# A change to a kernel

A Trainium2 kernel in Tile for eight cores. Each change is traced through the code before it is run; then its result is given, and at the end why.

## The inputs

From the reference program:

~~~python
D_MODEL = 1024
BATCH = 1
SEQ = 1024
DEPTH = 1
GRID_W = 64
CTX_LEN = 256
D_MIX = D_MODEL
SSD_WIDTH = D_MIX // 2
SSD_HEADDIM = 64
SSD_HEADS = SSD_WIDTH // SSD_HEADDIM
SSD_GROUPS = 2
HEADS_PER_GROUP = SSD_HEADS // SSD_GROUPS
SSD_STATE = 128
SSD_CONV = 3
SSD_CHUNK = 128
XBC_WIDTH = SSD_WIDTH + 2 * SSD_GROUPS * SSD_STATE
FNET_WIDTH = D_MIX // 4
FNET_GROUPS = 4
FNET_GDIM = FNET_WIDTH // FNET_GROUPS
POOL_WINDOWS = (2, 4, 8, 16)
POOL_WIDTH = D_MIX // 4
POOL_GDIM = POOL_WIDTH // len(POOL_WINDOWS)
D_FF = 256 * ((8 * D_MODEL // 3 + 255) // 256)
FFN_CONV = 3
OFF_Z = 0
OFF_XBC = OFF_Z + SSD_WIDTH
OFF_DT = OFF_XBC + XBC_WIDTH
OFF_FNET = OFF_DT + 2 * SSD_HEADS
OFF_POOL = OFF_FNET + FNET_WIDTH
N_IN = OFF_POOL + POOL_WIDTH
ALPHA = (2.0 * DEPTH) ** 0.25
BETA = (8.0 * DEPTH) ** -0.25
EPS = 1e-6
kernel_name = "hybrid_ssd_fourier_pool_convffn_prefix"
~~~

The reference program's inputs, by name, type and shape, before any split over the cores:

~~~text
x: bfloat16 [1, 1024, 1024]
c: bfloat16 [1, 1024]
ctx: bfloat16 [1, 256, 1024]
c_ctx: bfloat16 [1024]
w_ada: bfloat16 [1, 1024, 6144]
b_ada: bfloat16 [1, 6144]
w_in: bfloat16 [1, 1024, 2064]
ssd_conv_w: bfloat16 [1, 3, 1024]
ssd_conv_b: bfloat16 [1, 1024]
ssd_dt_bias: bfloat16 [1, 2, 8]
ssd_a_log: bfloat16 [1, 2, 8]
ssd_d: bfloat16 [1, 8]
ssd_norm_w: bfloat16 [1, 512]
fnet_w: bfloat16 [1, 4, 64, 64]
pool_w: bfloat16 [1, 4, 64, 64]
pool_scale: bfloat16 [1, 256]
w_out: bfloat16 [1, 1024, 1024]
ln1_g: bfloat16 [1, 1024]
ln1_b: bfloat16 [1, 1024]
ffn_w_up: bfloat16 [1, 1024, 5632]
ffn_conv_w: bfloat16 [1, 3, 3, 5632]
ffn_conv_b: bfloat16 [1, 5632]
ffn_w_down: bfloat16 [1, 2816, 1024]
ln2_g: bfloat16 [1, 1024]
ln2_b: bfloat16 [1, 1024]
~~~

## The kernel

This version passes the check below. Parts that the changes do not touch are left out, as marked.

~~~python
import numpy as np
import ml_dtypes
import concourse.bass as bass
from concourse import mybir
from concourse.kernels.custom_comms import mesh
from concourse.libnrt import ArmIdentity
from concourse.replica_groups import get_dma_mask_from_physical
F32 = mybir.dt.float32
BF = mybir.dt.bfloat16
ACT = mybir.ActivationFunctionType
ALU = mybir.AluOpType
G8 = [list(range(8))]
ALPHA = 2.0 ** 0.25
EPS = 1e-6
def input_shard_spec():
    r = ("core_a", "core_b", "hbm")
    return {
        "x": (None, r, None),
        "ctx": (None, r, None),
        "ssd_dt_bias": (None, None, r),
        "ssd_a_log": (None, None, r),
        "ssd_d": (None, r),
        "fnet_w": (None, ("core_a", "core_b"), None, "hbm"),
        "pool_w": (None, ("core_a", "core_b"), None, "hbm"),
        "pool_scale": (None, r),
    }
# ... lines 27 to 30 left out
    m_gt = (t > s).astype(np.float64)
    m_lt = (t < s).astype(np.float64)
# ... lines 33 to 39 left out
    ec = np.zeros((128, 8, 2, 128))
# ... lines 41 to 51 left out
    band = np.zeros((8, 128, 5, 128))
# ... lines 53 to 69 left out
def kernel(tc, ins, outs):
    nc = tc.nc
    out = outs[0]
    A = {k: v[:] for k, v in ins.items()}
    cst_np, ec_np, c64_np, band_np = _tables()
    cst_d = nc.inline_tensor(cst_np, name="cst_tab")
    ec_d = nc.inline_tensor(ec_np, name="ec_tab")
    c64_d = nc.inline_tensor(c64_np, name="c64_tab")
    band_d = nc.inline_tensor(band_np, name="band_tab")
    pid = nc.partition_id()
# ... lines 80 to 82 left out
    V = nc.vector
    PE = nc.tensor
    P = nc.gpsimd
    from contextlib import ExitStack
    with ExitStack() as es:
# ... lines 88 to 90 left out
        psm = es.enter_context(tc.psum_pool(name="psm", bufs=2))
        pac = es.enter_context(tc.psum_pool(name="pac", bufs=1))
        EN = mybir.EngineType
        es.enter_context(tc.manual_schedule(engines={EN.PE, EN.Activation, EN.DVE, EN.SP}))
        def T(name, shape, dt=BF, tag=None):
            return pool.tile(shape, dt, name=name, tag=tag or name)
        def MM(shape, dt=F32):
            return pmm.tile(shape, dt, name="mm", tag="mm")
        def SM(shape, dt=F32):
            return psm.tile(shape, dt, name="sm", tag="sm")
# ... lines 101 to 105 left out
        sb = T("sb_", [32, 128])
        s2 = T("s2", [128, 128])
        cst = T("cst", [128, 1056])
        wada = T("wada", [128, 8, 768])
        nh = T("nh", [128, 4], F32)
        epsc = T("epsc", [128, 1], F32)
        for t_, v_ in ((s1, 0.0), (sb, 0.0), (s2, 0.0), (nh, -0.5), (epsc, EPS)):
# ... lines 113 to 123 left out
        m_gt, m_lt = cst[:, 128:256], cst[:, 256:384]
# ... lines 125 to 129 left out
        winB = [T("winB%d" % i, [128, 8, n]) for i, n in enumerate((64, 64))]
        wdt = T("wdt", [128, 8, 2])
        wxA = T("wxA", [128, 8, 192])
        wxB = T("wxB", [128, 8, 128])
        wxd = T("wxd", [128, 2, 8, 2])
        wc = T("wc", [128, 8, 96])
        gx = T("gx", [64, 56, 64])
        w16 = T("w16", [128, 8, 2, 8])
# ... lines 138 to 154 left out
        CW = (128, 128, 96)
# ... lines 156 to 170 left out
        ec = T("ec", [128, 8, 2, 128])
        band = T("band", [128, 5, 128])
        q.dma_start(out=c64[:].rearrange("p a b c -> p (a b c)"), in_=c64_d[:, :])
        wout = T("wout", [128, 8, 1024])
        wo = A["w_out"][0]
        q.dma_start(out=plw[64:128, :], in_=A["pool_w"][0, 0])
        q.dma_start(out=pls[64:128, :], in_=A["pool_scale"].to_broadcast([64, 32]))
        r3 = T("r3", [66, 3, 32])
        for dy in range(3):
            for h in range(2):
                q.dma_start(out=r3[33 * h:33 * h + 33, dy, :],
                            in_=fw[dy, :, bass.ds(pid * 352 + h * 2816, 352)].rearrange("x (b c) -> x b c", c=32))
        wup = T("wup", [128, 8, 704])
        lnb = T("lnb", [128, 2, 1024])
        lnc = T("lnc", [128, 2, 1024])
        wu = A["ffn_w_up"][0].rearrange("(k p) c -> p k c", p=128)
        wd = A["ffn_w_down"][0].rearrange("(r c) n -> c r n", c=352)
        def rpow(mv, e):
            p = mv.shape[0]
            P.tensor_scalar(mv[:, 3:4], mv[:, 1:2], e, None, ALU.add)
            return P.tensor_tensor(mv[:, 3:4], mv[:, 3:4], nh[0:p, 0:1], ALU.pow).ins
        def aggr(name, st, p, e):
            mv = wk.tile([p, 4], F32, name=name + "mv", tag="lnmv")
            V.bn_aggr(mv[:, 0:2], st[:].rearrange("p a b -> p (a b)"))
            return mv, rpow(mv, e)
        def bstat(name, p):
            return wk.tile([p, 2, 6], F32, name=name + "st", tag="lnst")
        AG = "R p f -> S p R f"
        fl = lambda a: a.rearrange("p k t -> p (k t)")
        def gather(parts, stream):
            with tc.collective(replica_groups=G8, shared_outs=[o for o, _, _ in parts], sems=len(parts), stream=stream) as cc:
                incs = [cc.remote_dma_broadcast_einops(o, i, remote_sem=cc.sems[n], repeat=pat) for n, (o, i, pat) in enumerate(parts)]
                for n, (o, i, pat) in enumerate(parts):
                    cc.wait_inc(cc.sems[n], incs[n], acquire=[o])
        def warm(n):
            t_ = MM([128, 512])
            for _ in range(n):
                PE.matmul(t_[:], lhsT=ident, rhs=xn[:, 0:512], start=True, stop=True)
        EP1 = EPS / (ALPHA * ALPHA)
        hsx = T("hsx", [128, 8, 128])
        hsc = T("hsc", [128, 8, 32])
        hTx = [T("hT%d" % i, [128, 8, 4, 128]) for i in range(2)]
        hcc = T("hcc", [128, 8, 8, 32])
        xn = T("xn", [128, 1024])
# ... lines 215 to 218 left out
        ucB = T("ucB", [32, 258])
        for t_, n in ((ux, 1026), (u2, 1026), (ucx, 258), (ucB, 258)):
            P.memset(t_[:, 0:1], 0.0)
            P.memset(t_[:, n - 1:n], 0.0)
        nc.scalar.preload_act_table_set("silu_and_others")
        pt = SM([128, 32], BF)
        PE.transpose(pt[:], s1[:], ident[0:32, 0:32])
        cs = T("cs", [128, 2, 8])
# ... lines 227 to 233 left out
        mc, icx = aggr("lc", stc, 32, EPS)
        pa = SM([128, 2, 2])
        for j in range(2):
            for k in range(8):
                PE.matmul(pa[:, j], lhsT=wada[:, k, j * 128:j * 128 + 128], rhs=cs[:, :, k], start=k == 0, stop=k == 7)
        ptb = SM([128, 32], BF)
        PE.transpose(ptb[:], sb[:], ident[0:32, 0:32])
        for h in range(2):
# ... lines 242 to 244 left out
        V.tensor_copy(s1t[:], ptb[:, 0:8])
        V.tensor_tensor(msrc[:], pa[:], s1t[:, 0:2].unsqueeze(2).to_broadcast([128, 2, 2]), ALU.add)
        mal = T("mal", [128, 8, 4], F32)
        with tc.issue_after(ix):
            gather([(mal[:], msrc[:].rearrange("p a b -> p (a b)"), AG)], "ada")
        mv_ = mal[:].rearrange("p r (j v) -> p (r j) v", v=2)
        px = SM([128, 8, 128], BF)
        for k in range(8):
            PE.transpose(px[:, k], xn[:, k * 128:k * 128 + 128], ident)
        warm(2)
        V.tensor_copy(hsx[:, 0:4], px[:, 0:4])
        act(hsx[:, 4:8], px[:, 4:8], ACT.Copy)
        V.tensor_scalar(cn[:], ct[:], mc[:, 0:1], mc[:, 3:4], ALU.subtract, ALU.mult)
        pc = SM([128, 8, 32], BF)
        for k in range(8):
            PE.transpose(pc[:, k], cn[:, k * 128:k * 128 + 128], ident[0:32, 0:32])
        act(hsc[:], pc[:], ACT.Copy)
        with tc.issue_after(icx):
            gather([(hTx[i][:].rearrange("p r k t -> p r (k t)"), fl(hsx[:, 4 * i:4 * i + 4]), AG) for i in range(2)]
                   + [(hcc[:], hsc[:], "R p k t -> S p k R t")], "h")
        warm(8)
        def hx(h, k):
            return hTx[k // 4][:, 4 * h:4 * h + 4, k % 4, :]
        hcf = hcc[:].rearrange("p k r t -> p k (r t)")
        sc1 = T("sc1", [128, 8, 2], F32)
        V.tensor_scalar(sc1[:], mv_[:, 8:16], 1.0, None, ALU.add)
        shb = T("shb", [128, 8, 2])
        WA = ((0, 64), (64, 128), (128, 192))
        WB = ((0, 64), (64, 128))
        for k in range(8):
            for i in (2, 0, 1):
                a, b = WA[i]
                V.tensor_scalar(wxA[:, k, a:b], winA[i][:, k], sc1[:, k, 0:1], None, ALU.mult)
        V.tensor_copy(shb[:], mv_[:, 0:8])
        for k in range(8):
            act(wc[:, k, 0:64], winA[0][:, k], ACT.Copy, scale=sc1[:, k, 1:2])
            act(wc[:, k, 64:96], winA[2][:, k, 0:32], ACT.Copy, scale=sc1[:, k, 1:2])
        fp = T("fp", [128, 1024])
        def mmk(ps, i, h, ks):
            for k in ks:
                if i == 1:
                    for g in range(2):
                        PE.matmul(ps[64 * g:64 * g + 64], lhsT=wxA[:, k, 128:192], rhs=hx(g, k), start=k == 0, stop=k == 7)
                else:
                    PE.matmul(ps[:], lhsT=wxA[:, k, 0:128] if i == 0 else wxB[:, k], rhs=hx(h, k), start=k == 0, stop=k == 7)
        def pbias(ps, i):
            parts = {0: [(winA[0], 0, 64), (winA[1], 64, 128)], 1: [(winA[2], 0, 64), (winA[2], 64, 128)], 3: [(winB[0], 0, 64), (winB[1], 64, 128)]}[i]
            for w_, a, b in parts:
                for k in range(8):
                    PE.matmul(ps[a:b], lhsT=w_[:, k], rhs=shb[:, k], start=k == 0, stop=k == 7)
        bu = T("bu", [128, 6, 2], F32)
        blocks = [(1, 0, MM([128, 512]))] + [(0, h, MM([128, 512])) for h in range(2)]
        for i, h, ps in blocks:
            mmk(ps, i, h, range(4))
        pbA = SM([128, 2, 2])
        for i in range(2):
            pbias(pbA[:, i], i)
        V.tensor_copy(bu[:, 0:2], pbA[:])
        V.tensor_copy(s2[64:65, 64:128], s2[64:65, 0:64])
        col = T("col", [128, 128], F32)
        colb = T("colb", [128, 16])
        dg1 = T("dg1", [64, 6, 64])
        for n, (i, h, ps) in enumerate(blocks):
            mmk(ps, i, h, range(4, 8))
            if n == 0:
                for g in range(2):
                    act(u2[:, 1 + 512 * g:513 + 512 * g], ps[64 * g:64 * g + 64], ACT.Identity, bias=bu[64 * g:64 * g + 64, 1, 0:1])
                ps2 = SM([128, 128], BF)
                PE.transpose(ps2[:], s2[:], ident)
                V.tensor_copy(col[:], ps2[:])
                V.tensor_copy(colb[:], ps2[:, 0:16])
                V.tensor_tensor(dg1[:], ident[0:64, 0:64].unsqueeze(1).to_broadcast([64, 6, 64]), colb[0:64, 0:6].unsqueeze(2).to_broadcast([64, 6, 64]), ALU.mult)
            else:
                V.tensor_scalar(ux[:, 1 + 512 * h:513 + 512 * h], ps[:], bu[:, 0, 0:1], None, ALU.add)
        V.tensor_copy(wdt[:], w16[:, :, :, bass.ds(V.partition_id(), 1)].rearrange("p k d h -> p k (d h)"))
        for v in range(2):
            V.tensor_tensor(wxd[:, v], wdt[:], sc1[:, :, v:v + 1].to_broadcast([128, 8, 2]), ALU.mult)
        snd = T("snd", [64, 1280])
        ps = MM([128, 512])
        for tp in range(3):
            for g in range(2):
                PE.matmul(ps[64 * g:64 * g + 64], lhsT=dg1[:, 3 + tp], rhs=u2[:, 512 * g + tp:512 * g + tp + 512], start=tp == 0, stop=tp == 2)
        for g in range(2):
            act(snd[:, 512 * g:512 * g + 512], ps[64 * g:64 * g + 64], ACT.Silu, bias=col[64 * g:64 * g + 64, 64:65])
        pcb = MM([32, 256])
        for k in range(8):
            PE.matmul(pcb[:], lhsT=wc[:, k, 64:96], rhs=hcf[:, k], start=k == 0, stop=k == 7)
        act(ucB[:, 1:257], pcb[:], ACT.Identity, bias=bu[0:32, 1, 1:2])
        ps = MM([32, 256])
        for tp in range(3):
            PE.matmul(ps[:], lhsT=dg1[0:32, 3 + tp, 0:32], rhs=ucB[:, tp:tp + 256], start=tp == 0, stop=tp == 2)
        act(snd[0:32, 1024:1280], ps[:], ACT.Silu, bias=col[0:32, 64:65])
        nc.scalar.preload_act_table_set("natural_log_exp_and_others")
        BT = T("BT", [128, 1280])
        CT = T("CT", [128, 1024])
        pa_of = {ArmIdentity(k, n=128).logical: ArmIdentity(k, n=128).pa for k in range(128)}
        with tc.collective(replica_groups=G8, shared_outs=[BT[:], CT[:]], sems=2, stream="grp") as cc:
            for arm in tc.SwitchCoreId([EN.Pool], n=128):
                rank = arm.logical % 8
                chip = [pa_of[arm.logical - rank + r] for r in range(8)]
                r0 = 4 * (rank // 4)
                po_ = 32 * (rank - r0)
                for r in range(r0, r0 + 4):
                    m_ = get_dma_mask_from_physical(chip[rank].phys, chip[r].phys)
                    for n, (o, i) in enumerate(((BT[po_:po_ + 32], snd[0:32]), (CT[po_:po_ + 32], snd[32:64, 0:1024]))):
                        cc.remote_dma(o, i, remote_sem=cc.sems[n], pid=chip[r].pnc, routing_id=chip[r].rid, dma_engine_mask=m_)
                cnt = sum(get_dma_mask_from_physical(chip[r].phys, chip[rank].phys).bit_count() for r in range(r0, r0 + 4))
                for n, o in enumerate((BT, CT)):
                    cc.wait_inc(cc.sems[n], cnt, acquire=[o[:]])
        pa2 = SM([128, 4])
        for j in range(4):
            for k in range(8):
                PE.matmul(pa2[:, j:j + 1], lhsT=wada[:, k, 256 + j * 128:384 + j * 128], rhs=cs[:, 0, k:k + 1], start=k == 0, stop=k == 7)
        ms2 = T("ms2", [128, 4], F32)
        V.tensor_tensor(ms2[:], pa2[:], s1t[:, 2:6], ALU.add)
        ma2 = T("ma2", [128, 8, 4], F32)
        gather([(ma2[:], ms2[:], AG)], "ada")
        m2v = ma2[:].rearrange("p r j -> p (r j)")
        pcx = MM([64, 256])
        for k in range(8):
            PE.matmul(pcx[:], lhsT=wc[:, k, 0:64], rhs=hcf[:, k], start=k == 0, stop=k == 7)
        act(ucx[:, 1:257], pcx[:], ACT.Identity, bias=bu[0:64, 0, 1:2])
        ea = T("ea", [128, 2], F32)
        act(ea[:], sc4[:, 2:4], ACT.Exp)
        pdt = SM([128, 10, 2])
        for c in list(range(2, 10)) + [0, 1]:
            for k in range(8):
                l = hcf[:, k, 128 * c:128 * c + 128] if c < 2 else hTx[k // 4][:, c - 2, k % 4, :]
                PE.matmul(pdt[:, c], lhsT=l, rhs=wxd[:, 1 if c < 2 else 0, k], start=k == 0, stop=k == 7)
        pbB = SM([128, 4, 2])
        for v in range(2):
            for k in range(8):
                PE.matmul(pbB[:, 2 + v], lhsT=shb[:, k, v:v + 1].to_broadcast([128, 128]), rhs=wdt[:, k], start=k == 0, stop=k == 7)
        pbias(pbB[:, 1], 3)
        V.tensor_copy(bu[:, 3:6], pbB[:, 1:4])
        V.tensor_tensor(bu[:, 4:6], bu[:, 4:6], sc4[:, 0:2].unsqueeze(1).to_broadcast([128, 2, 2]), ALU.add)
        dv = T("dv", [128, 10, 2], F32)
        V.tensor_tensor(dv[:, 0:2], pdt[:, 0:2], bu[:, 5:6].to_broadcast([128, 2, 2]), ALU.add)
        V.tensor_tensor(dv[:, 2:10], pdt[:, 2:10], bu[:, 4:5].to_broadcast([128, 8, 2]), ALU.add)
        dtmp = T("dtmp", [128, 10, 2], F32)
        act(dtmp[:], dv[:], ACT.Abs)
        act(dtmp[:], dtmp[:], ACT.Exp, scale=-1.0)
        act(dtmp[:], dtmp[:], ACT.Ln, bias=1.0)
        dt = T("dt", [128, 2, 10], F32)
        V.scalar_tensor_tensor(dt[:].rearrange("p d c -> p c d"), dv[:], 0.0, dtmp[:], ALU.max, ALU.add)
        dA = T("dA", [128, 2, 10])
        V.scalar_tensor_tensor(dA[:], dt[:], -1.0, ea[:].unsqueeze(2).to_broadcast([128, 2, 10]), ALU.mult, ALU.mult)
        spk = T("spk", [128, 4, 2, 8, 128])
        U, E, ecs, W = (spk[:, i] for i in range(4))
        for d in range(2):
            V.tensor_tensor(U[:, d], (m_gt, m_lt)[d].unsqueeze(1).to_broadcast([128, 8, 128]),
                            dA[:, d, 2:10].unsqueeze(2).to_broadcast([128, 8, 128]), ALU.mult)
        for i, (a, b) in enumerate(WB):
            for k in range(8):
                V.tensor_scalar(wxB[:, k, a:b], winB[i][:, k], sc1[:, k, 0:1], None, ALU.mult)
        gcol = T("gcol", [128, 16])
        V.tensor_copy(gcol[:, 0:8], m2v[:, 0:8])
        V.tensor_copy(gcol[:, 8:16], m2v[:, 24:32])
        sc2 = T("sc2", [128, 8], F32)
        V.tensor_scalar(sc2[:], m2v[:, 16:24], 1.0, None, ALU.add)
        sh2 = T("sh2", [128, 8])
        V.tensor_copy(sh2[:], m2v[:, 8:16])
        for t_ in (ec, wout):
            V.tensor_copy(t_[0:1].rearrange("p a b c -> p (a b c)")[:, 0:1] if t_ is ec else t_[0:1, 0, 0:1], gcol[0:1, 0:1])
        q.dma_start(out=ec[:].rearrange("p a b c -> p (a b c)"), in_=ec_d[:, :])
        q.dma_start(out=band[:].rearrange("p a b -> p (a b)"), in_=band_d[bass.ds(pid, 1)].rearrange("o p n -> (o p) n"))
        q.dma_start(out=wout[64:128], in_=wo[0:512].rearrange("(r p) c -> p r c", p=64))
        q.dma_start(out=wout[0:32], in_=wo[512:768].rearrange("(r p) c -> p r c", p=32))
        q.dma_start(out=wout[32:64], in_=wo[768:1024].rearrange("(r p) c -> p r c", p=32))
        for o, src, n in ((0, 0, 256), (256, 2816, 256), (512, 256, 96), (608, 3072, 96)):
            q.dma_start(out=wup[:, :, o:o + n], in_=wu[:, :, bass.ds(pid * 352 + src, n)])
        for i, nm in enumerate(("ln1_g", "ln1_b")):
            q.dma_start(out=lnb[:, i], in_=A[nm].to_broadcast([128, 1024]))
        for i, nm in enumerate(("ln2_g", "ln2_b")):
            q.dma_start(out=lnc[:, i], in_=A[nm].to_broadcast([128, 1024]))
        pg = SM([64, 16, 32])
        for m in range(16):
            PE.matmul(pg[:, m], lhsT=c64[:, m // 2, m % 2], rhs=fnw[:], start=True, stop=True)
        act(gx[:, 0:8].rearrange("p a b -> p (a b)"), pg[:].rearrange("p a b -> p (a b)"), ACT.Copy)
        for i in range(1, 7):
            V.tensor_copy(gx[:, i * 8:i * 8 + 8], gx[:, 0:8])
        pd = SM([128, 4, 10])
        PE.matmul(pd[:, 0], lhsT=m_gt, rhs=dA[:, 0], start=True, stop=True)
        PE.matmul(pd[:, 1], lhsT=m_lt, rhs=dA[:, 1], start=True, stop=True)
        PE.matmul(pd[:, 2:4], lhsT=ones, rhs=dA[:], start=True, stop=True)
        dec = T("dec", [128, 4, 10], F32)
        act(dec[:], pd[:], ACT.Exp)
        wst = T("wst", [128, 2, 10])
        V.tensor_tensor(wst[:], dec[:, 0:2], dt[:], ALU.mult)
        dtb = T("dtb", [128, 2, 10])
        V.tensor_copy(dtb[:], dt[:])
        plx = T("plx", [128, 32])
        V.tensor_tensor(plx[64:128], plw[64:128], pls[64:128], ALU.mult)
        di = T("di", [128, 128])
        V.tensor_scalar(di[:], ident, sc4[:, 4:5], None, ALU.mult)
        def decay(d, h):
            vm = (v_le, v_ge)[d]
            ps = MM([128, 4, 128])
            PE.matmul(ps[:], lhsT=ident, rhs=(neg_f, neg_b)[d].unsqueeze(1).to_broadcast([128, 4, 128]), start=True, stop=False, skip_group_check=True)
            for c in range(4):
                PE.matmul(ps[:, c], lhsT=U[:, d, 4 * h + c], rhs=vm, start=False, stop=c == 3, skip_group_check=True)
            act(E[:, d, 4 * h:4 * h + 4], ps[:], ACT.Exp)
            pe = MM([128, 4, 128])
            for c in range(4):
                i = 2 + 4 * h + c
                PE.matmul(pe[:, c], lhsT=dA[:, d, i:i + 1].to_broadcast([128, 128]), rhs=vm, start=True, stop=True)
            act(ecs[:, d, 4 * h:4 * h + 4], pe[:], ACT.Exp)
        def proj_f(h):
            ps = MM([128, 512])
            mmk(ps, 3, h, range(8))
            V.tensor_scalar(fp[:, 512 * h:512 * h + 512], ps[:], bu[:, 3, 0:1], None, ALU.add)
        decay(0, 0)
        decay(0, 1)
        proj_f(0)
        gb = T("gb", [128, 2, 1024])
        def gates(i):
            for h in range(2):
                ps = SM([128, 4, 128])
                for b in range(4):
                    n = i * 8 + h * 4 + b
                    PE.matmul(ps[:, b], lhsT=gcol[:, n:n + 1].to_broadcast([128, 128]), rhs=ident, start=True, stop=True)
                act(gb[:, i, 512 * h:512 * h + 512].rearrange("p (a b) -> p a b", a=4), ps[:], ACT.Copy, scale=1.0 / ALPHA)
        gates(0)
        decay(1, 0)
        decay(1, 1)
        wdn02 = [T("wdn%d" % j, [128, 8, 1024], tag=("wada", "spk")[j // 2]) for j in (0, 2)]
        wdn1 = [T("wdn1%d" % i, [128, 2, 1024], tag=("wxA", "wxB", "wc", "ec")[i]) for i in range(4)]
        proj_f(1)
        for r in range(8):
            V.tensor_scalar(wout[64:128, r], wout[64:128, r], col[64:128, 12 + r:13 + r], None, ALU.mult)
        X = T("X", [128, 10, 64])
        Bt = T("Bt", [128, 10, 128])
        sz = T("sz", [128, 1024])
        Xw = T("Xw", [128, 10, 2, 64])
        def conv_tok(ps, src, off, kind, n, bo):
            for tp in range(3):
                PE.matmul(ps, lhsT=src[:, off + tp:off + tp + 128], rhs=dg1[0:src.shape[0], kind * 3 + tp, 0:n], start=tp == 0, stop=False)
            PE.matmul(ps, lhsT=ones[0:1, :], rhs=brow[:, bo:bo + n], start=False, stop=True)
        act(sz[64:128], ux[64:128, 1:1025], ACT.Silu)
        ps = MM([128, 8, 64])
        for c in range(8):
            conv_tok(ps[:, c], ux[0:64], c * 128, 0, 64, 0)
        act(X[:, 2:10], ps[:], ACT.Silu)
        ps = MM([128, 2, 64])
        for c in range(2):
            conv_tok(ps[:, c], ucx[:], c * 128, 0, 64, 0)
        act(X[:, 0:2], ps[:], ACT.Silu)
        for d in range(2):
            V.tensor_tensor(Xw[:, :, d], X[:], wst[:, d].unsqueeze(2).to_broadcast([128, 10, 64]), ALU.mult)
        for r in range(8):
            (P if r > 6 else V).tensor_tensor(wout[:, r], wout[:, r], gb[:, 0], ALU.mult)
        nc.scalar.preload_act_table_set("silu_and_others")
        Ec = U[:, 0]
        for d in range(2):
            (V, P)[d].tensor_tensor(U[:, d], E[:, d], dtb[:, d, 2:10].unsqueeze(2).to_broadcast([128, 8, 128]), ALU.mult)
        V.tensor_tensor(Ec, U[:, 0], U[:, 1], ALU.add)
        pbt = [SM([128, 4, 128], BF) for h in range(2)]
        for c in range(8):
            PE.transpose(pbt[c // 4][:, c % 4], BT[:, c * 128:c * 128 + 128], ident)
        for h in range(2):
            act(Bt[:, 2 + 4 * h:6 + 4 * h], pbt[h][:], ACT.Copy)
        pbt = SM([128, 2, 128], BF)
        for c in range(2):
            PE.transpose(pbt[:, c], BT[:, 1024 + c * 128:1152 + c * 128], ident)
        act(Bt[:, 0:2], pbt[:], ACT.Copy)
        Hs = T("Hs", [128, 2, 10, 64], F32)
        S = T("S", [128, 10, 2, 64], F32)
        for c0, n in ((0, 2), (2, 4), (6, 4)):
            ps = MM([128, n, 128])
            for c in range(n):
                PE.matmul(ps[:, c], lhsT=Bt[:, c0 + c], rhs=Xw[:, c0 + c].rearrange("p d e -> p (d e)"), start=True, stop=True)
# ... lines 516 to 518 left out
        CE = T("CE", [128, 2, 8, 128])
        Hb = T("Hb", [128, 2, 8, 64])
        pgs = []
        for h in range(2):
            pgm = MM([128, 4, 128])
            for c in range(4):
                o = (4 * h + c) * 128
# ... lines 526 to 528 left out
        for h in range(2):
            act(pgb[:, 4 * h:4 * h + 4], pgs[h][:], ACT.Copy)
        pp = SM([128, 8, 32])
        for a in range(8):
            PE.matmul(pp[:, a], lhsT=fp[64:128, a * 128:a * 128 + 128], rhs=plx[64:128, :], start=True, stop=True)
        pk = T("pk", [128, 8, 32])
        act(pk[:], pp[:], ACT.Copy)
        pq = MM([128, 512])
        for a in range(8):
            r = gx[:, 0:7 * a + 1:a, :] if a else gx[:, 0:1, :].to_broadcast([64, 8, 64])
            PE.matmul(pq[:], lhsT=fp[0:64, a * 128:a * 128 + 128], rhs=r, start=a == 0, stop=a == 7)
        Q = T("Q", [128, 8, 2, 32])
# ... lines 541 to 543 left out
        for i in range(1, 9):
# ... lines 545 to 549 left out
            if i in (2, 3):
                h = i - 2
                V.tensor_tensor(W[:, 0, 4 * h:4 * h + 4], Ec[:, 4 * h:4 * h + 4], pgb[:, 4 * h:4 * h + 4], ALU.mult)
        act(Hb[:, 0, 4:8], Hs[:, 0, 5:9], ACT.Copy)
        V.tensor_copy(Hb[:, 1, 4:8], Hs[:, 1, 5:9])
        for d in range(2):
            P.tensor_tensor(CE[:, d].rearrange("p c l -> p (c l)"), CT[:], ecs[:, d].rearrange("p c l -> p (c l)"), ALU.mult)
        yp = [pac.tile([128, 4, 128], F32, name="acc%d" % h, tag="acc%d" % h) for h in range(2)]
        for c in range(8):
# ... lines 559 to 561 left out
        for h in range(2):
            po = MM([128, 4, 128])
            for b in range(4):
                a = 4 * h + b
                o = po[32:64, b]
                PE.matmul(o, lhsT=pk[:, a], rhs=band[:, 0 if a == 0 else 2 if a == 7 else 1], start=True, stop=False)
                if a > 0:
                    PE.matmul(o, lhsT=pk[:, a - 1], rhs=band[:, 3], start=False, stop=a == 7)
                if a < 7:
                    PE.matmul(o, lhsT=pk[:, a + 1], rhs=band[:, 4], start=False, stop=True)
            act(mixT[32:64, 4 * h:4 * h + 4], po[32:64], ACT.Copy)
        for h in range(2):
            pf = MM([32, 4, 128])
            for b in range(4):
                for ri in range(2):
                    PE.matmul(pf[:, b], lhsT=Q[:, 4 * h + b, ri], rhs=ec[:, 4 * h + b, ri], start=ri == 0, stop=ri == 1)
            act(mixT[0:32].rearrange("p s t -> p (s t)").rearrange("p (q b) -> p b q", b=8)[:, 4 * h:4 * h + 4], pf[:], ACT.Copy)
        for c in range(8):
# ... lines 580 to 588 left out
        act(r3p[:], r3[:].rearrange("p d c -> p c d"), ACT.Copy)
        pb2 = SM([128, 6])
        UPT = ((256, 128), (0, 128), (384, 128), (128, 128), (512, 128), (640, 64))
        for i, (o, w_) in enumerate(UPT):
            for p0 in range(0, 128, w_):
                for k in range(8):
                    PE.matmul(pb2[p0:p0 + w_, i:i + 1], lhsT=wup[:, k, o:o + w_], rhs=sh2[:, k:k + 1], start=k == 0, stop=k == 7)
        pw3 = SM([96, 66], BF)
        PE.transpose(pw3[:], r3p[:].rearrange("p c d -> p (c d)"), ident[0:66, 0:66])
        bup = T("bup", [128, 6], F32)
        act(bup[:], pb2[:], ACT.Copy)
        wcol = T("wcol", [96, 66])
        act(wcol[:], pw3[:], ACT.Copy)
        def wdn(j, r):
            return wdn1[r // 2][0:CW[j], r % 2] if j == 1 else wdn02[j // 2][0:CW[j], r]
        sq = T("sq", [128, 8, 128], tag="fp")
        pr = SM([128, 2, 128])
        lr = T("lr", [128, 2, 128], F32)
        rr = T("rr", [128, 2, 128])
        warm(4)
        z = [pac.tile([128, 512], F32, name="acc%d" % h, tag="acc%d" % h) for h in range(2)]
        for g in range(2):
            V.tensor_tensor(sq[64:128, 4 * g:4 * g + 4], rx[64:128, 4 * g:4 * g + 4], rx[64:128, 4 * g:4 * g + 4], ALU.mult)
            for r in range(4):
                PE.matmul(pr[64:128, g], lhsT=ones[64:128, 0:64], rhs=sq[64:128, 4 * g + r], start=r == 0, stop=r == 3)
        for h in range(2):
            PE.matmul(z[h][:], lhsT=ident, rhs=xt[:, 512 * h:512 * h + 512], start=True, stop=False)
        warm(2)
        act(lr[64:128], pr[64:128], ACT.Ln, scale=1.0 / 256, bias=epsc[64:128, 0:1])
        act(rr[64:128], lr[64:128], ACT.Exp, scale=-0.5)
        for g in range(2):
            V.tensor_tensor(rx[64:128, 4 * g:4 * g + 4], rx[64:128, 4 * g:4 * g + 4], rr[64:128, g:g + 1].to_broadcast([64, 4, 128]), ALU.mult)
        for t_ in (wdn02[0], wdn1[0], wdn1[1], wdn1[2], wdn1[3]):
            V.tensor_copy(t_[0:1, 0, 0:1], rr[64:65, 0, 0:1])
        q.dma_start(out=wdn02[0][:], in_=wd[0:128])
        for i in range(4):
            q.dma_start(out=wdn1[i][:], in_=wd[128:256, 2 * i:2 * i + 2])
        gates(1)
        nc.scalar.preload_act_table_set("gelu_apprx_tanh_and_others")
        st1 = bstat("l1", 128)
        for h in range(2):
            o = z[h][:]
            for r in range(8):
                PE.matmul(o, lhsT=rx[:, r], rhs=wout[:, r, 512 * h:512 * h + 512], start=False, stop=r == 7)
        kst = T("kst", [96, 66, 32])
        P.tensor_tensor(kst[:], i3.unsqueeze(1).to_broadcast([96, 66, 32]), wcol[:].unsqueeze(2).to_broadcast([96, 66, 32]), ALU.mult)
        for k in range(8):
            V.tensor_scalar(wup[:, k], wup[:, k], sc2[:, k:k + 1], None, ALU.mult)
        for h in range(2):
            V.bn_stats(st1[:, h], z[h][:])
# ... lines 639 to 645 left out
        for h in range(2):
            sl = slice(512 * h, 512 * h + 512)
            if h:
                act(x1f[:, sl], x1f[:, sl], ACT.Copy, scale=m1[:, 3:4])
                V.tensor_tensor(x1[:, sl], x1f[:, sl], lnb[:, 1, sl], ALU.add)
            else:
                V.scalar_tensor_tensor(x1[:, sl], x1f[:, sl], m1[:, 3:4], lnb[:, 1, sl], ALU.mult, ALU.add)
            V.bn_stats(st2[:, h], x1[:, sl])
        m2, _ = aggr("l2", st2, 128, EPS)
        xn2 = T("xn2", [128, 1024], tag="CT")
        pxs = [SM([128, 4, 128], BF) for h in range(2)]
        h2s = T("h2s", [128, 8, 128], tag="hsx")
        warm(6)
        for h in range(2):
            V.tensor_scalar(xn2[:, 512 * h:512 * h + 512], x1[:, 512 * h:512 * h + 512], m2[:, 0:1], m2[:, 3:4], ALU.subtract, ALU.mult)
# ... lines 661 to 664 left out
        V.tensor_copy(h2s[:, 4:8], pxs[1][:])
        h2x = [T("h2%d" % i, [128, 2, 8, 2, 128], tag="hT%d" % i) for i in range(2)]
        gather([(h2x[i // 2][:, i % 2].rearrange("p r k t -> p r (k t)"), fl(h2s[:, 2 * i:2 * i + 2]), AG) for i in range(4)], "h")
        warm(10)
        ap_ = [T("ap%d" % i, [128, 18, 66], tag=("Hs", "S", "dg1", "CE", "Xw", "Bt")[i]) for i in range(6)]
        for a in ap_:
# ... lines 671 to 677 left out
        stk0 = T("stk0", [96, 4, 1056], tag="gx")
        stk12 = T("stk12", [96, 2, 4, 1056], tag="wout")
        stk2 = T("stk2", [96, 4, 1056])
        stk3 = T("stk3", [96, 2, 1056], tag="hcc")
        stk = {1: stk0[:], 2: stk12[:, 0], 3: stk12[:, 1], 4: stk2[:], 5: stk3[:]}
        def up(i, h, ks, ps):
            o, w_ = UPT[i]
            for k in ks:
                PE.matmul(ps, lhsT=wup[:, k, o:o + w_], rhs=h2x[k // 4][:, k // 2 % 2, 4 * h:4 * h + 4, k % 2, :], start=k == 0, stop=k == 7)
        def up_out(i, h, p0, ps):
            w_ = UPT[i][1]
            act(ap_[i][0:w_, 1 + 8 * h:9 + 8 * h, 1:65], ps.rearrange("p (a b) -> p a b", a=8), ACT.Identity, bias=bup[p0:p0 + w_, i:i + 1])
        def stack(i):
            src = ap_[i][:].rearrange("p a b -> p (a b)")
            for b in range(UPT[i][1] // 32):
                w0 = src[32 * b:32 * b + 32, 0:1056]
                win3 = bass.AP(w0.tensor, w0.offset, [list(w0.ap[0]), [66, 3], [1, 1056]])
                q.dma_start(out=stk[i][:, b, :], in_=win3)
        def tap(j, h, t):
            dy, dx = divmod(t, 3)
            return ap_[2 * j][:, 8 * h + dy:8 * h + dy + 8, dx:dx + 64], col[:, 32 + 9 * j + t:33 + 9 * j + t]
        def taps_first(j):
            for h in range(2):
                w0, c0 = tap(j, h, 0)
                act(cacc[j][h][:].rearrange("p (a b) -> p a b", a=8), w0, ACT.Copy, scale=c0)
        def taps_rest(j):
            for t in range(1, 9):
                for h in range(2):
                    o = cacc[j][h][:].rearrange("p (a b) -> p a b", a=8)
                    w0, c0 = tap(j, h, t)
                    V.scalar_tensor_tensor(o, w0, c0, o, ALU.mult, ALU.add)
        def taps_gelu(j):
            for h in range(2):
                act(gg[j][:, 512 * h:512 * h + 512], cacc[j][h][:], ACT.Gelu_apprx_tanh, bias=col[:, 23 + j:24 + j])
        KI = lambda blk, dx: (blk // 11) * 33 + dx * 11 + blk % 11
        hid = [wk.tile([128, 8, 128], BF, name="hid", tag="hid") for j in range(3)]
        CSRC = {(0, 0): [(1, b) for b in range(4)], (0, 1): [(3, b) for b in range(4)], (0, 2): [(4, b) for b in range(3)], (1, 1): [(2, b) for b in range(4)], (1, 2): [(4, 3), (5, 0), (5, 1)]}
        def conv(hf, j):
            w_ = CW[j]
            for h in range(2):
                ps = MM([128, 8, 64])
                for dx in range(3):
                    for b, (ti, tb) in enumerate(CSRC[hf, j]):
                        sv = stk[ti][:, tb, :].rearrange("p (y x) -> p y x", x=66)
                        blk = hf * 11 + j * 4 + b
# ... lines 723 to 725 left out
                if hf:
                    act(gg[j][0:w_, 512 * h:512 * h + 512], pv, ACT.Gelu_apprx_tanh, bias=bias)
                else:
                    V.scalar_tensor_tensor(hid[j][0:w_, 4 * h:4 * h + 4].rearrange("p a b -> p (a b)"), pv, bias, gg[j][0:w_, 512 * h:512 * h + 512], ALU.add, ALU.mult)
            if not hf:
                mesh.tile_mesh_alltoall_device(tc, hr[j][0:w_], hid[j][0:w_], replica_groups=G8, stream="h")
        def wdn_scale(j):
            for r in range(8):
                V.tensor_tensor(wdn(j, r), wdn(j, r), gb[0:CW[j], 1], ALU.mult)
        z2 = [pac.tile([128, 512], F32, name="acc%d" % h, tag="acc%d" % h) for h in range(2)]
        def down(j):
            w_ = CW[j]
            for h in range(2):
                o = z2[h][:]
                if j == 0:
                    PE.matmul(o, lhsT=ident, rhs=x1[:, 512 * h:512 * h + 512], start=True, stop=False)
                for r in range(8):
                    PE.matmul(o, lhsT=hr[j][0:w_, r], rhs=wdn(j, r)[:, 512 * h:512 * h + 512], start=False, stop=(j == 1 and r == 7))
        V.tensor_copy(wdn02[1][0:1, 0, 0:1], h2x[1][0:1, 1, 0, 0, 0:1])
        q.dma_start(out=wdn02[1][0:96], in_=wd[256:352])
        wdn_scale(0)
        wdn_scale(1)
        fb4 = [(n, h, MM([128, 512])) for n in range(2) for h in range(2)]
        for i in range(3):
            for n, h, ps in fb4:
                up(n, h, range(2 * i, 2 * i + 2), ps[:])
        for n, h, ps in fb4:
            up(n, h, range(6, 8), ps[:])
            up_out(n, h, 0, ps[:])
            if h and n:
                stack(1)
            elif h:
                taps_first(0)
        taps_rest(0)
        wdn_scale(2)
        ps = MM([128, 512])
        for k in range(8):
            for h in range(2):
# ... lines 764 to 767 left out
        for n in (4, 2, 3):
            for h in range(2):
                ps = MM([128, 512])
                up(n, h, range(8), ps[:])
                up_out(n, h, 0, ps[:])
# ... lines 773 to 786 left out
        PC = ((0, 256), (256, 256), (512, 512))
        y1 = T("y1", [128, 1024], tag="xn")
        yo = [T("yo%d" % p, [128, n], tag=("cn", "hsx", "CT")[p]) for p, (_, n) in enumerate(PC)]
        ya = [T("ya%d" % p, [128, 8, n], tag=("hT0", "gx", "hT1")[p]) for p, (_, n) in enumerate(PC)]
        def mean_gain(p):
            o, n = PC[p]
            V.scalar_tensor_tensor(y1[:, o:o + n], z2[o // 512][:, o % 512:o % 512 + n], m3[:, 0:1], lnc[:, 0, o:o + n], ALU.subtract, ALU.mult)
        def rstd_bias(p):
            o, n = PC[p]
            V.scalar_tensor_tensor(yo[p][:], y1[:, o:o + n], m3[:, 3:4], lnc[:, 1, o:o + n], ALU.mult, ALU.add)
# ... lines 797 to 801 left out
        rstd_bias(2)
        with tc.collective(replica_groups=G8, shared_outs=[t_[:] for t_ in ya], sems=3, stream="h") as cc:
            for arm in tc.SwitchCoreId([EN.Pool], n=128):
                rank = arm.logical % 8
                chip = [pa_of[arm.logical - rank + r] for r in range(8)]
                masks = [get_dma_mask_from_physical(a.phys, chip[0].phys) for a in chip]
                for p in range(3):
                    cc.remote_dma(ya[p][:, rank], yo[p][:], remote_sem=cc.sems[p], pid=chip[0].pnc,
                                  routing_id=chip[0].rid, dma_engine_mask=masks[rank])
                if rank == 0:
                    for p in range(3):
                        cc.wait_inc(cc.sems[p], sum(m.bit_count() for m in masks), acquire=[ya[p][:]])
        with tc.If(pid == 0):
            for p, (o, n) in enumerate(PC):
                q.dma_start(out=out[0].rearrange("(r p) d -> p r d", p=128)[:, :, o:o + n], in_=ya[p][:])
~~~

## The check

Each version is built for the chip and then run in the instruction-level simulator with its race detector on. The run must end, and the outputs must be finite and agree with the reference within bounds. A version can fail by a data race, a semaphore race, a deadlock, NaN or inf, wrong values, a read of memory that it has not written, or a refusal by the build. The simulator fills memory that was never written with NaN and refuses most reads of bytes that still belong to an earlier tile. Tile gives a tile its slot at its first write; tiles of one tag take their slots in the order in which the code first writes them, while other ready work may be reordered; a deadlock over slots is found when the kernel is built. The race detector takes semaphore waits and drains, with what follows from them, as order. Queue order serves between TensorE's matmuls and transposes, except in the row-tile case below; on another engine it does not order a compute instruction's write after an earlier compute instruction's read, whatever the distance. It also counts as data races, when nothing orders them, two engines on one PSUM bank and 32-partition quadrant, reads included; two matmuls from different row tiles of one tiling mode into one bank and quadrant; and two Pool instructions in which different Q7 cores both read or both write the same 16 partitions, the cores being counted from each operand's start partition. A wait on an engine's compute instruction covers its earlier compute instructions. Most reads of SBUF or PSUM bytes last written under another tensor's name are refused, padding included.

## Change 1, to the kernel above

~~~diff
--- before.py
+++ after.py
@@ -304,6 +304,9 @@
         col = T("col", [128, 128], F32)
         colb = T("colb", [128, 16])
         dg1 = T("dg1", [64, 6, 64])
+        V.tensor_copy(wdt[:], w16[:, :, :, bass.ds(V.partition_id(), 1)].rearrange("p k d h -> p k (d h)"))
+        for v in range(2):
+            V.tensor_tensor(wxd[:, v], wdt[:], sc1[:, :, v:v + 1].to_broadcast([128, 8, 2]), ALU.mult)
         for n, (i, h, ps) in enumerate(blocks):
             mmk(ps, i, h, range(4, 8))
             if n == 0:
@@ -316,9 +319,6 @@
                 V.tensor_tensor(dg1[:], ident[0:64, 0:64].unsqueeze(1).to_broadcast([64, 6, 64]), colb[0:64, 0:6].unsqueeze(2).to_broadcast([64, 6, 64]), ALU.mult)
             else:
                 V.tensor_scalar(ux[:, 1 + 512 * h:513 + 512 * h], ps[:], bu[:, 0, 0:1], None, ALU.add)
-        V.tensor_copy(wdt[:], w16[:, :, :, bass.ds(V.partition_id(), 1)].rearrange("p k d h -> p k (d h)"))
-        for v in range(2):
-            V.tensor_tensor(wxd[:, v], wdt[:], sc1[:, :, v:v + 1].to_broadcast([128, 8, 2]), ALU.mult)
         snd = T("snd", [64, 1280])
         ps = MM([128, 512])
         for tp in range(3):
@@ -330,11 +330,24 @@
         for k in range(8):
             PE.matmul(pcb[:], lhsT=wc[:, k, 64:96], rhs=hcf[:, k], start=k == 0, stop=k == 7)
         act(ucB[:, 1:257], pcb[:], ACT.Identity, bias=bu[0:32, 1, 1:2])
+        pdt = MM([128, 10, 2])
+        def dt_proj(cs_):
+          for c in cs_:
+            for k in range(8):
+                l = hcf[:, k, 128 * c:128 * c + 128] if c < 2 else hTx[k // 4][:, c - 2, k % 4, :]
+                PE.matmul(pdt[:, c], lhsT=l, rhs=wxd[:, 1 if c < 2 else 0, k], start=k == 0, stop=k == 7)
+        dt_proj(range(2, 6))
         ps = MM([32, 256])
         for tp in range(3):
             PE.matmul(ps[:], lhsT=dg1[0:32, 3 + tp, 0:32], rhs=ucB[:, tp:tp + 256], start=tp == 0, stop=tp == 2)
         act(snd[0:32, 1024:1280], ps[:], ACT.Silu, bias=col[0:32, 64:65])
         nc.scalar.preload_act_table_set("natural_log_exp_and_others")
+        dt_proj((6, 7, 8, 9, 0, 1))
+        pbB = SM([128, 4, 2])
+        for v in range(2):
+            for k in range(8):
+                PE.matmul(pbB[:, 2 + v], lhsT=shb[:, k, v:v + 1].to_broadcast([128, 128]), rhs=wdt[:, k], start=k == 0, stop=k == 7)
+        pbias(pbB[:, 1], 3)
         BT = T("BT", [128, 1280])
         CT = T("CT", [128, 1024])
         pa_of = {ArmIdentity(k, n=128).logical: ArmIdentity(k, n=128).pa for k in range(128)}
@@ -366,16 +379,6 @@
         act(ucx[:, 1:257], pcx[:], ACT.Identity, bias=bu[0:64, 0, 1:2])
         ea = T("ea", [128, 2], F32)
         act(ea[:], sc4[:, 2:4], ACT.Exp)
-        pdt = SM([128, 10, 2])
-        for c in list(range(2, 10)) + [0, 1]:
-            for k in range(8):
-                l = hcf[:, k, 128 * c:128 * c + 128] if c < 2 else hTx[k // 4][:, c - 2, k % 4, :]
-                PE.matmul(pdt[:, c], lhsT=l, rhs=wxd[:, 1 if c < 2 else 0, k], start=k == 0, stop=k == 7)
-        pbB = SM([128, 4, 2])
-        for v in range(2):
-            for k in range(8):
-                PE.matmul(pbB[:, 2 + v], lhsT=shb[:, k, v:v + 1].to_broadcast([128, 128]), rhs=wdt[:, k], start=k == 0, stop=k == 7)
-        pbias(pbB[:, 1], 3)
         V.tensor_copy(bu[:, 3:6], pbB[:, 1:4])
         V.tensor_tensor(bu[:, 4:6], bu[:, 4:6], sc4[:, 0:2].unsqueeze(1).to_broadcast([128, 2, 2]), ALU.add)
         dv = T("dv", [128, 10, 2], F32)
@@ -389,14 +392,6 @@
         V.scalar_tensor_tensor(dt[:].rearrange("p d c -> p c d"), dv[:], 0.0, dtmp[:], ALU.max, ALU.add)
         dA = T("dA", [128, 2, 10])
         V.scalar_tensor_tensor(dA[:], dt[:], -1.0, ea[:].unsqueeze(2).to_broadcast([128, 2, 10]), ALU.mult, ALU.mult)
-        spk = T("spk", [128, 4, 2, 8, 128])
-        U, E, ecs, W = (spk[:, i] for i in range(4))
-        for d in range(2):
-            V.tensor_tensor(U[:, d], (m_gt, m_lt)[d].unsqueeze(1).to_broadcast([128, 8, 128]),
-                            dA[:, d, 2:10].unsqueeze(2).to_broadcast([128, 8, 128]), ALU.mult)
-        for i, (a, b) in enumerate(WB):
-            for k in range(8):
-                V.tensor_scalar(wxB[:, k, a:b], winB[i][:, k], sc1[:, k, 0:1], None, ALU.mult)
         gcol = T("gcol", [128, 16])
         V.tensor_copy(gcol[:, 0:8], m2v[:, 0:8])
         V.tensor_copy(gcol[:, 8:16], m2v[:, 24:32])
@@ -406,23 +401,34 @@
         V.tensor_copy(sh2[:], m2v[:, 8:16])
         for t_ in (ec, wout):
             V.tensor_copy(t_[0:1].rearrange("p a b c -> p (a b c)")[:, 0:1] if t_ is ec else t_[0:1, 0, 0:1], gcol[0:1, 0:1])
-        q.dma_start(out=ec[:].rearrange("p a b c -> p (a b c)"), in_=ec_d[:, :])
-        q.dma_start(out=band[:].rearrange("p a b -> p (a b)"), in_=band_d[bass.ds(pid, 1)].rearrange("o p n -> (o p) n"))
         q.dma_start(out=wout[64:128], in_=wo[0:512].rearrange("(r p) c -> p r c", p=64))
         q.dma_start(out=wout[0:32], in_=wo[512:768].rearrange("(r p) c -> p r c", p=32))
         q.dma_start(out=wout[32:64], in_=wo[768:1024].rearrange("(r p) c -> p r c", p=32))
+        q.dma_start(out=ec[:].rearrange("p a b c -> p (a b c)"), in_=ec_d[:, :])
+        q.dma_start(out=band[:].rearrange("p a b -> p (a b)"), in_=band_d[bass.ds(pid, 1)].rearrange("o p n -> (o p) n"))
         for o, src, n in ((0, 0, 256), (256, 2816, 256), (512, 256, 96), (608, 3072, 96)):
             q.dma_start(out=wup[:, :, o:o + n], in_=wu[:, :, bass.ds(pid * 352 + src, n)])
         for i, nm in enumerate(("ln1_g", "ln1_b")):
             q.dma_start(out=lnb[:, i], in_=A[nm].to_broadcast([128, 1024]))
         for i, nm in enumerate(("ln2_g", "ln2_b")):
             q.dma_start(out=lnc[:, i], in_=A[nm].to_broadcast([128, 1024]))
+        wdn0 = T("wdn0", [128, 8, 1024], tag="wada")
+        q.dma_start(out=wdn0[:], in_=wd[0:128])
+        spk = T("spk", [128, 4, 2, 8, 128])
+        U, E, ecs, W = (spk[:, i] for i in range(4))
+        for d in range(2):
+            V.tensor_tensor(U[:, d], (m_gt, m_lt)[d].unsqueeze(1).to_broadcast([128, 8, 128]),
+                            dA[:, d, 2:10].unsqueeze(2).to_broadcast([128, 8, 128]), ALU.mult)
+        for i, (a, b) in enumerate(WB):
+            for k in range(8):
+                V.tensor_scalar(wxB[:, k, a:b], winB[i][:, k], sc1[:, k, 0:1], None, ALU.mult)
         pg = SM([64, 16, 32])
         for m in range(16):
             PE.matmul(pg[:, m], lhsT=c64[:, m // 2, m % 2], rhs=fnw[:], start=True, stop=True)
         act(gx[:, 0:8].rearrange("p a b -> p (a b)"), pg[:].rearrange("p a b -> p (a b)"), ACT.Copy)
         for i in range(1, 7):
             V.tensor_copy(gx[:, i * 8:i * 8 + 8], gx[:, 0:8])
+        warm(6)
         pd = SM([128, 4, 10])
         PE.matmul(pd[:, 0], lhsT=m_gt, rhs=dA[:, 0], start=True, stop=True)
         PE.matmul(pd[:, 1], lhsT=m_lt, rhs=dA[:, 1], start=True, stop=True)
@@ -467,9 +473,10 @@
         gates(0)
         decay(1, 0)
         decay(1, 1)
-        wdn02 = [T("wdn%d" % j, [128, 8, 1024], tag=("wada", "spk")[j // 2]) for j in (0, 2)]
+        wdn02 = [wdn0, T("wdn2", [128, 8, 1024], tag="spk")]
         wdn1 = [T("wdn1%d" % i, [128, 2, 1024], tag=("wxA", "wxB", "wc", "ec")[i]) for i in range(4)]
-        proj_f(1)
+        V.tensor_tensor(U[:, 0], E[:, 0], dtb[:, 0, 2:10].unsqueeze(2).to_broadcast([128, 8, 128]), ALU.mult)
+        P.tensor_tensor(U[:, 1], E[:, 1], dtb[:, 1, 2:10].unsqueeze(2).to_broadcast([128, 8, 128]), ALU.mult)
         for r in range(8):
             V.tensor_scalar(wout[64:128, r], wout[64:128, r], col[64:128, 12 + r:13 + r], None, ALU.mult)
         X = T("X", [128, 10, 64])
@@ -489,14 +496,13 @@
         for c in range(2):
             conv_tok(ps[:, c], ucx[:], c * 128, 0, 64, 0)
         act(X[:, 0:2], ps[:], ACT.Silu)
+        Ec = U[:, 0]
+        for r in range(8):
+            (P if r > 3 else V).tensor_tensor(wout[:, r], wout[:, r], gb[:, 0], ALU.mult)
         for d in range(2):
             V.tensor_tensor(Xw[:, :, d], X[:], wst[:, d].unsqueeze(2).to_broadcast([128, 10, 64]), ALU.mult)
-        for r in range(8):
-            (P if r > 6 else V).tensor_tensor(wout[:, r], wout[:, r], gb[:, 0], ALU.mult)
+        proj_f(1)
         nc.scalar.preload_act_table_set("silu_and_others")
-        Ec = U[:, 0]
-        for d in range(2):
-            (V, P)[d].tensor_tensor(U[:, d], E[:, d], dtb[:, d, 2:10].unsqueeze(2).to_broadcast([128, 8, 128]), ALU.mult)
         V.tensor_tensor(Ec, U[:, 0], U[:, 1], ALU.add)
         pbt = [SM([128, 4, 128], BF) for h in range(2)]
         for c in range(8):
@@ -618,11 +624,11 @@
         act(rr[64:128], lr[64:128], ACT.Exp, scale=-0.5)
         for g in range(2):
             V.tensor_tensor(rx[64:128, 4 * g:4 * g + 4], rx[64:128, 4 * g:4 * g + 4], rr[64:128, g:g + 1].to_broadcast([64, 4, 128]), ALU.mult)
-        for t_ in (wdn02[0], wdn1[0], wdn1[1], wdn1[2], wdn1[3]):
+        for t_ in (wdn02[1], wdn1[0], wdn1[1], wdn1[2], wdn1[3]):
             V.tensor_copy(t_[0:1, 0, 0:1], rr[64:65, 0, 0:1])
-        q.dma_start(out=wdn02[0][:], in_=wd[0:128])
         for i in range(4):
             q.dma_start(out=wdn1[i][:], in_=wd[128:256, 2 * i:2 * i + 2])
+        q.dma_start(out=wdn02[1][0:96], in_=wd[256:352])
         gates(1)
         nc.scalar.preload_act_table_set("gelu_apprx_tanh_and_others")
         st1 = bstat("l1", 128)
@@ -741,8 +747,6 @@
                     PE.matmul(o, lhsT=ident, rhs=x1[:, 512 * h:512 * h + 512], start=True, stop=False)
                 for r in range(8):
                     PE.matmul(o, lhsT=hr[j][0:w_, r], rhs=wdn(j, r)[:, 512 * h:512 * h + 512], start=False, stop=(j == 1 and r == 7))
-        V.tensor_copy(wdn02[1][0:1, 0, 0:1], h2x[1][0:1, 1, 0, 0, 0:1])
-        q.dma_start(out=wdn02[1][0:96], in_=wd[256:352])
         wdn_scale(0)
         wdn_scale(1)
         fb4 = [(n, h, MM([128, 512])) for n in range(2) for h in range(2)]
~~~

### Trace

1. The hunks in order.
 - (a) `wdt` and `wxd` writes move before the `blocks` loop (VectorE).
 - (b) `pdt` becomes an `MM` tile. Its matmuls are split by `dt_proj(range(2, 6))` and `dt_proj((6, 7, 8, 9, 0, 1))`, and the `pbB` matmuls also move before the `BT`/`CT` collective.
 - (c) The old places of `pdt` and `pbB` are removed.
 - (d) `spk`, the `U` writes and the `wxB` writes move below the DMA list, the `ec`/`band` and `wout` DMAs swap, and `wdn0` (tag `wada`) is loaded early.
 - (e) `warm(6)` is added before `pd`.
 - (f) `wdn02` is built from `wdn0` and a new `wdn2` (tag `spk`). The `U = E * dtb` products move up and `proj_f(1)` moves down.
 - (g) `wout` products split at r > 3 between VectorE and Pool, and come before `Xw`.
 - (h) The touch loop takes `wdn02[1]`, and its DMA follows those of `wdn1`.
 - (i) The late touch and DMA of `wdn02[1]` go.

2. Hunk (a): are the sources ready? `w16` is loaded in lines left out, but the old read stood only a little later, and Tile orders a read after its write. `sc1` is written well above by `V.tensor_scalar(sc1[:], mv_[:, 8:16], ...)`. The new position waits on nothing that the `blocks` matmuls produce. `wxd` is [128,2,8,2] and both v are filled before any `dt_proj`. Closed.

3. Hunk (b), PSUM slots. `pmm`'s count is left out; `fb4` keeps four `MM` tiles open at once, so there are at least four. With `psm` 2 and `pac` 2 that makes the eight banks. Could `pdt` starve another tile? Three slots go to `blocks`, a fourth to the conv `ps`. `pcb`, `pdt`, `ps` [32,256] and `pcx` follow as slots come free. `blocks` tiles are released by ACT (`u2`) and VectorE (`ux`), neither of which needs `pdt`. `pdt` stays open over `ps` and `pcx` only; both are evacuated by ACT without it. `dv` then frees it before `warm(6)` and `decay`. No cycle.

4. Accumulation in `pdt`. For c = 2, k = 0 starts, k = 7 stops; then c = 3, and so to 5. Then `ps` runs in another bank, then c = 6..9, 0, 1. Each start clears the whole bank's has_written bits over the written quadrants, as the Trainium skill says on PSUM. Only bits are cleared, and every earlier c is finished by then, so its data stays. All ten columns are written before `dv` reads. Inputs: c < 2 takes `hcf` and `wxd[:, 1]`, others `hTx[k // 4][:, c - 2, k % 4]`; c = 9 gives index 7 of 8. These are the old operands.

5. `pbB` in `psm` (2 slots). Earlier tiles are `pbA` (read into `bu[:, 0:2]`) and `ps2` (read into `col` and `colb`). `pbB` takes one, `pa2` the other. `pa2` is read by `ms2`, which on VectorE precedes `V.tensor_copy(bu[:, 3:6], pbB[:, 1:4])`. `pg` comes after both reads in the code. Could VectorE wait on PE while PE waits for a slot? `pa2` needs only `ps2`'s release, done already. `pbB[:, 0]` is never written, yet the read covers 1:4 only. Closed.

6. Hunk (d), the `wada` tag. `wada` is [128,8,768], 12288 B per partition; `wdn0` is 16384 B, as the old `wdn0` of that tag was, so the slot does not grow. The last printed readers of `wada` are the `pa2` matmuls (columns 256 to 767), placed before the DMA in the code, so `wdn0`'s first write waits for that release. On the SP queue, do earlier or later DMAs hold what `pa2` needs? `pa2` needs `wada` and `cs`, both from far above. The DMA fills the whole tile, so no byte of the older name is read in `wdn_scale(0)`. Order of first writes: `wada`, then `wdn0`. Sound.

7. `spk` now sits below `gcol`, `sc2`, `sh2`. Its first writes are the `U` products, before `decay`. `wxB` is filled before `proj_f(0)`. The `ec` and `wout` touches still precede their DMAs, so the swap alters only queue order. `warm(6)` writes an `MM` tile that no one reads, with `xn` and `ident` full; six complete groups into one bank. Harmless.

8. Hunk (f): does `U = E * dtb` overwrite `U` before `decay` has read it? `decay` reads `U[:, d, 4h + c]` as lhsT on PE; the last is `decay(1, 1)`, above the new products. Tile makes the VectorE and Pool writes wait for those PE reads and for ACT's `E`. `dtb` is written before the first `decay`. `U[:, 1]` is on Pool, SBUF only and 128 partitions from 0 on every operand. `V.tensor_tensor(Ec, U[:, 0], U[:, 1], ALU.add)` waits on Pool across engines. `Ec` is only a view, assigned before that line. Closed.

9. `proj_f(1)` comes after the `X` convs and `Xw`. It reads `wxB`, `hTx` and `bu[:, 3]`, writes `fp[:, 512:1024]`; `pp` and `pq`, the readers, stand later. `wdn1[1]` (tag `wxB`) is first written after `rr`. VectorE reaches the evacuation after `Xw`, which needs ACT's `X`, which needs the two conv tiles; none needs `proj_f(1)`. Clean.

10. Hunk (g). r = 0..3 on VectorE, 4..7 on Pool; each row of `wout` is first scaled by `col` on VectorE over 64:128, an ordered dependency. Consecutive Pool products name the same partitions from 0, so a core meets only its own 16, which answers the Trainium skill's warning about Pool instructions crossing cores. `gb[:, 0]` is only read by both engines. Could Pool's wait in the `grp` collective form a cycle? That wait needs `snd` from four cores, and `snd` needs nothing from these products.

11. Hunks (h), (i): `wdn2` in `spk`, 16384 B, same as `spk` (4*2*8*128*2). Last `spk` readers: `Ec` into `W`, `ecs` into `CE`, and the `yp` matmuls in lines left out. All stand before `rx`'s norm, so before the touch. Is there a cycle by the touch on VectorE waiting for release? It waits on PE and Pool work already upstream of `rr`. `wdn02[1]` is [0:96] by DMA, and `wdn(2, r)` reads [0:96]. The touched element is overwritten by the DMA, ordered after it. The removed `h2x` touch only delayed the load; `h2x` is guarded by its own acquire.

12. Forecast: no fault followed from any step. The riskiest new access is the early DMA into `wdn0` over `wada`, closed by the `pa2` matmuls preceding it in the code and so gating the slot. Next is the `pdt` tile held across `ps` and `pcx`, closed by the four slots that `fb4` proves. Remaining doubt lies in left-out readers of `spk` or `wada`. A pass is expected.

Verdict before the run: it passes the check (chance of passing: 85 in 100).

### Result

The version passed the check.

## Why change 1 passed

A near version deadlocked:

~~~text
concourse.bass_interp.DeadlockException: Deadlock detected!
Tile ap2_2585 (needed by I-2597, InstMemset from kernel.py::677) is waiting for a slot of tag 'dg1' of pool 'sb' (bufs=1); all of that tag's slots are held by dg1_413.
Tile sm_1870 (needed by I-1871, InstMatmult from kernel.py::370) is waiting for a slot of tag 'sm' (without tag= or offset=, a tile's tag is its name) of pool 'psm' (bufs=2); all of that tag's slots are held by sm_464, sm_551.
If the tiles on a line above must be live at the same time, raise bufs= for their tag or give some of them another tag.
[cut]
~~~

From that version to this one:

~~~diff
--- before.py
+++ after.py
@@ -331,5 +331,5 @@
             PE.matmul(pcb[:], lhsT=wc[:, k, 64:96], rhs=hcf[:, k], start=k == 0, stop=k == 7)
         act(ucB[:, 1:257], pcb[:], ACT.Identity, bias=bu[0:32, 1, 1:2])
-        pdt = SM([128, 10, 2])
+        pdt = MM([128, 10, 2])
         def dt_proj(cs_):
           for c in cs_:
~~~

The easiest place to break was the two-slot pool `psm`. The change puts the `pdt` and `pbB` matmuls ahead of `pa2`, while their readers, `V.tensor_copy(bu[:, 3:6], pbB[:, 1:4])` and the two `dv` lines, stay after `V.tensor_tensor(ms2[:], pa2[:], ...)`.

`manual_schedule` lists DVE and PE, so VectorE keeps code order and `ms2` comes first. Three `SM` tiles would then be open at once. `pa2` could get no slot until `bu` or `dv` ran, and both stand behind `ms2`, which needs `pa2`.

`pdt = MM([128, 10, 2])` removes one of the three. `psm` then holds only `pbB` and `pa2`, and `pdt` sits in a `pmm` slot over `ps` and `pcx`, both emptied by ScalarE. `fb4` shows that pool to have at least four slots.

The near version differs only in `pdt = SM([128, 10, 2])`. Its message has `sm_1870` waiting with both `sm` slots held by `sm_464` and `sm_551`. Counting back from the diff's headers, the matmul named is the one that writes `pa2`, so the holders are `pdt` and `pbB`, the two `SM` tiles just before it whose readers stand behind `ms2`; the 86 numbers between 464 and 551 fit the 80 `pdt` matmuls and the `ps` tile with its three matmuls, its `act` and the preload. The `ap2`/`dg1` line likely follows from the stall, since later readers of `dg1` are never reached. The deciding rule, slots against reader order, comes from the code and the message.

On a chip. No chip run of this version is shown, and a pass in the simulator leaves that open.

The trace in hindsight. Step 5 decided it: it counts `pbB` and `pa2` in two `psm` slots and sees that `ms2` precedes the `bu` copy. Step 3 closes the other half, `pdt` in `pmm`.

Step 10 is false in "Could Pool's wait in the `grp` collective form a cycle? That wait needs `snd` from four cores": `cc.wait_inc` by default executes nothing and holds no engine. Later accesses of the acquired `BT` and `CT` wait for the count.

The other sums recount as written: 12288 B for `wada`, 16384 B each for `wdn0` and `spk`.

Step 6 guessed that `q` is the SP queue, and step 11 rested on left-out readers of `spk`; the pass shows that neither led to a fault in the checker, though not which queue `q` is.

To carry over. When matmuls into a pool of few slots move ahead of another tile of that tag but their readers stay behind that tile's reader on an engine kept in code order, count the tiles open together against `bufs`.
